# A change to a kernel

A Trainium2 kernel in raw Bass. Each change is traced through the code before it is run; then its result is given, and at the end why.

## The inputs

From the reference program:

~~~python
D_MODEL = 1024
BATCH = 1
SEQ = 1024
DEPTH = 1
N_MEM = 256
Q_BLOCK = 128
RMS_EPS = 1e-6
NEG_INF = -1e30
ROPE_THETA = 10000.0
POS_OFFSET_MAX = 1024
DIFF_HEADS = 8
DIFF_HALF_DIM = 32
DIFF_V_DIM = 2 * DIFF_HALF_DIM
DIFF_QK_WIDTH = DIFF_HEADS * 2 * DIFF_HALF_DIM
DIFF_WIDTH = DIFF_HEADS * DIFF_V_DIM
MLA_HEADS = 8
MLA_Q_RANK = 256
MLA_KV_RANK = 128
MLA_NOPE_DIM = 64
MLA_ROPE_DIM = 32
MLA_QK_DIM = MLA_NOPE_DIM + MLA_ROPE_DIM
MLA_V_DIM = 64
MLA_WIDTH = MLA_HEADS * MLA_V_DIM
MIX_WIDTH = DIFF_WIDTH + MLA_WIDTH
IN_SPLITS = (DIFF_QK_WIDTH,
             2 * DIFF_QK_WIDTH,
             2 * DIFF_QK_WIDTH + DIFF_WIDTH,
             2 * DIFF_QK_WIDTH + DIFF_WIDTH + MLA_Q_RANK,
             2 * DIFF_QK_WIDTH + DIFF_WIDTH + MLA_Q_RANK + MLA_KV_RANK)
IN_PROJ_WIDTH = IN_SPLITS[-1] + MLA_ROPE_DIM
MEM_HEADS = 4
MEM_HEAD_DIM = 128
MEM_WIDTH = MEM_HEADS * MEM_HEAD_DIM
N_GROUPS = 4
EXPERTS_PER_GROUP = 8
N_EXPERTS = N_GROUPS * EXPERTS_PER_GROUP
def setup_inputs(seed=0):
    out = dict(first_inputs(seed))
    for name, value in second_inputs(seed + 1).items():
        if name != "x":
            out[name + "_2"] = value
    return out
def setup_inputs(seed=0):
    import zlib
    import numpy as np
    out = dict(_drawn_inputs(seed))
    spreads = {}
    factors = {'diff_lambda_k2': 7.369,
     'norm_cross_g': 5.804,
     'norm_mem_g': 4.333,
     'b_group_router': 11.488,
     'b_expert_router': 3.342,
     'fox_q_gain_2': 7.179,
     'fox_k_gain_2': 8.0,
     'mlstm_i_bias_2': 200.0,
     'mlstm_h_gain_2': 4.057,
     'swa_q_gain_2': 8.0,
     'swa_k_gain_2': 8.0,
     'swa_sinks_2': 200.0,
     'rel_bias_2': 3.206}
    for name, (base, spread) in spreads.items():
        noise = np.random.default_rng([zlib.crc32(name.encode()), seed]).standard_normal(out[name].shape)
        drawn = base * np.exp(spread * noise) if base else spread * noise
        out[name] = jnp.asarray(drawn.astype(out[name].dtype))
    for name, factor in factors.items():
        out[name] = (out[name] * factor).astype(out[name].dtype)
    return out
~~~

## The kernel

This version passes the check below. Parts that the changes do not touch are left out, as marked.

~~~python
from contextlib import ExitStack
import numpy as np
import concourse.bass as bass
from concourse import mybir
F32 = mybir.dt.float32
F32R = mybir.dt.float32r
I32 = mybir.dt.int32
U32 = mybir.dt.uint32
ALU = mybir.AluOpType
ACT = mybir.ActivationFunctionType
AX = mybir.AxisListType.X
P = 128
S = 1024
D = 1024
ST = S // P
KD = D // P
HALF = 512
EPS = 1e-6
NEG = -1e30
DIFF_HEADS, DIFF_HALF, DIFF_V = 8, 32, 64
DIFF_QK = DIFF_HEADS * 2 * DIFF_HALF
DIFF_W = DIFF_HEADS * DIFF_V
MLA_HEADS, MLA_QR, MLA_KVR, NOPE, ROPE, MLA_V = 8, 256, 128, 64, 32, 64
MLA_QK = NOPE + ROPE
# ... lines 25 to 41 left out
HD = 64
C_FQ, C_FF, C_CU, C_MQ, C_MI, C_MO, C_SQ = 0, 768, 772, 1540, 2308, 2316, 2572
C_FV, C_MV, C_SV, C_GATES = 512, 2052, 3212, 3340
D_FF = 2816
FFC = D_FF // P
HALF_FF = FFC // 2
HID_A11, HID_S1, HID_S2, HID_S3, HID_A12, HID_A22, HID_S4 = range(7)
# ... lines 49 to 78 left out
class Core:
    def __init__(self, nc, ctx, dram, out, scratch):
        self.nc, self.ctx, self.dram, self.out = nc, ctx, dram, out
        self.scratch = scratch
        self.chains, self.names = {}, {}
        sb = self.sb
        self.banks = [[ctx.enter_context(nc.semaphore(f"bank{n}_{i}")) for i in range(SEMS)] for n in range(2)]
        self.bank, self.taken = 0, 0
        self.soft = {n: ctx.enter_context(nc.semaphore(n)) for n in (
            "rows_gathered0", "rows_gathered1", *(f"outputs_gathered{b}" for b in range(4)),
            *(f"spare_weights{s}" for s in range(RAW + RAW_DOWN)))}
        self.heads_in = [ctx.enter_context(nc.semaphore(f"first_mixer_heads_in{b}")) for b in range(2)]
        self.query_turns = ctx.enter_context(nc.semaphore("query_turns"))
        self.memory_in = ctx.enter_context(nc.semaphore("memory_rows_in"))
        self.memory_kv_in = [ctx.enter_context(nc.semaphore(f"memory_kv_in{n}")) for n in range(4)]
        self.memory_out_in = ctx.enter_context(nc.semaphore("memory_out_in"))
        self.memory_steps = {n: ctx.enter_context(nc.semaphore(f"memory_{n}")) for n in (
            "squares", "means", "roots", "rstds", "scales", "turns", "gained")}
        self.odd_rows_kept = ctx.enter_context(nc.semaphore("odd_rows_kept"))
        self.row_weights_in = [ctx.enter_context(nc.semaphore(f"row_weights_in{b}")) for b in range(2)]
        self.expert_highs = ctx.enter_context(nc.semaphore("expert_up_highs"))
# ... lines 100 to 105 stand in the diff
            self.down_parts = pair(self, "moe_down_ws", [P, 2 * D], overlaid)
        self.X = sb("X", [P, ST, D])
        self.x_spilled = ctx.enter_context(nc.semaphore("x_spilled"))
        self.x_reloaded = ctx.enter_context(nc.semaphore("x_reloaded"))
        self.ident = sb("ident", [P, P])
# ... lines 111 to 117 left out
        for e in ("dve", "act", "pool"):
            self.chains[e] = Chain(ctx.enter_context(nc.semaphore(f"{e}_own")))
# ... lines 120 to 122 left out
    def sb(self, name, shape, dt=F32, ctx=None):
        return (ctx or self.ctx).enter_context(self.nc.sbuf_tensor(self.unused(name), shape, dt))
# ... lines 125 to 131 left out
    def sems(self, phase, names):
        n = len(names.split())
        got = self.banks[self.bank][self.taken:self.taken + n]
        assert len(got) == n, phase
        self.taken += n
        return got
# ... lines 138 to 147 left out
def pair(k, name, shape, ctx):
    return k.sb(f"{name}_high", shape, F32R, ctx), k.sb(f"{name}_low", shape, F32R, ctx)
def add_product(nc, out, w, x, start, stop):
    if not isinstance(w, tuple):
        return nc.tensor.matmul(out, w, x, start=start, stop=stop)
    nc.tensor.matmul(out, w[0], x[0], start=start, stop=False)
    nc.tensor.matmul(out, w[0], x[1], start=False, stop=False)
    return nc.tensor.matmul(out, w[1], x[0], start=False, stop=stop)
def part(x, *index):
    return tuple(t[index] for t in x) if isinstance(x, tuple) else x[index]
# ... lines 158 to 185 left out
    steps(0, per_round, before=False, own=True)
# ... lines 187 to 189 left out
    steps(rounds, max(lag for lag, _ in stages), before=True, own=False)
def norm_turn(k, phase, X, tiles, gain, HT, rows_out=None, rows_gain=None, save=None):
    nc = k.nc
    pairs = tiles // 2
    with k.phase() as ctx:
# ... lines 195 to 198 left out
        plain = [tile[:].rearrange("p (c s) -> p c s", s=P) for tile in junk]
# ... lines 200 to 203 left out
        even_squares, odd_squares, mean_ready, root_ready, rstd_ready, scaled_ready, turns, stored, kept0, kept1, highs, lows0, lows1, passed = k.sems(
            phase, "even_squares odd_squares mean_ready root_ready rstd_ready scaled_ready turns stored kept0 kept1 highs lows0 lows1 passed")
        kept, lows = (kept0, kept1), (lows0, lows1)
        block = ctx.enter_context(nc.Block())
# ... lines 208 to 310 left out
def project_rows(k, phase, w, n_chunks, src, kc, dest, scale=1.0, gain=None, tokens=S, low=None, column_scale=None):
    nc = k.nc
    to_dram = not isinstance(dest, tuple)
    with k.phase() as ctx:
# ... lines 315 to 319 left out
        acc = [k.ps(f"{phase}_acc{b}", [P, max(tokens, HALF)], ctx) for b in range(2)]
        if gain is not None:
            square = k.sb(f"{phase}_square", [P, S], ctx=ctx)
            norm = k.sb(f"{phase}_norm", [P, S], ctx=ctx)
            sums = k.ps(f"{phase}_sums", [P, S], ctx)
            squared, summed, meaned, rooted = k.sems(phase, "squared summed meaned rooted")
        w_in0, w_in1, products, split, passed, evacuated, stored0, stored1, highs = k.sems(
            phase, "w_in0 w_in1 products split passed evacuated stored0 stored1 highs")
        stores = 1 if low is None else 2
        w_in, stored = (w_in0, w_in1), (stored0, stored1)
        block = ctx.enter_context(nc.Block())
# ... lines 331 to 340 left out
        def _(sp):
            def load(j, b, r):
                if paired:
                    sp.wait_ge(split, 2 * j + 2)
                else:
                    sp.wait_ge(products, j + 1)
                sp.dma_start(raw[b][:, :, :], w_view[:, :, bass.ds(j * P, P)]).then_inc(w_in[b], 16)
# ... lines 348 to 450 left out
def project_tokens(k, phase, loads, n_cols, src, kc, dest, tiles=ST):
    nc = k.nc
    pieces = [(c, min(HALF, n_cols - c)) for c in range(0, n_cols, HALF)]
    with k.phase() as ctx:
        weights = k.sb(f"{phase}_w", [P, kc, n_cols], ctx=ctx)
        tokens = [k.sb(f"{phase}_tokens{b}", [P, kc, P], ctx=ctx) for b in range(2)]
        acc = [k.ps(f"{phase}_acc{b}", [P, 2 * HALF], ctx) for b in range(2)]
        w_in, copied, products, evacuated, passed = k.sems(phase, "w_in copied products evacuated passed")
        block = ctx.enter_context(nc.Block())
# ... lines 460 to 503 left out
def project_values(k, phase, loads, n_cols, src, places, spare=None):
# ... lines 505 to 512 left out
        acc = [k.ps(f"{phase}_acc{b}", [P, count, HALF], ctx) for b in range(2)]
        w_in0, w_in1, w_in2, w_in3, highs, lows, products, evacuated = k.sems(
            phase, "w_in0 w_in1 w_in2 w_in3 highs lows products evacuated")
        w_in = (w_in0, w_in1, w_in2, w_in3)
        block = ctx.enter_context(nc.Block())
# ... lines 518 to 554 left out
def project_residual(k, phase, w, src, kc, split_src=False):
    nc = k.nc
    with k.phase() as ctx:
# ... lines 558 to 563 left out
        rows = [k.sb(f"{phase}_rows{b}", [P, S], ctx=ctx) for b in range(2)]
        acc = [k.ps(f"{phase}_acc{b}", [P, S], ctx) for b in range(2)]
        turned = [k.ps(f"{phase}_turned{b}", [P, ST, P], ctx) for b in range(2)]
        w_in0, w_in1, products, split, src_split, passed, evacuated, turns, added = k.sems(
            phase, "w_in0 w_in1 products split src_split passed evacuated turns added")
        w_in = (w_in0, w_in1)
        block = ctx.enter_context(nc.Block())
# ... lines 571 to 638 left out
def first_tokens(k, H, vd):
    nc = k.nc
    with k.phase() as ctx:
# ... lines 642 to 645 left out
        plain = k.sb("ft_plain", [P, KD, P], ctx=ctx)
# ... lines 647 to 651 left out
        acc = [k.ps(f"ft_acc{b}", [P, DIFF_W], ctx) for b in range(2)]
# ... lines 653 to 660 left out
        block = ctx.enter_context(nc.Block())
# ... lines 662 to 862 left out
def first_rows(k, H, vm, heads):
    nc = k.nc
    N, N_LATENT, KPE, FIRST_DIFF, HEADS_BEHIND = 12, 3, 3, 4, 5
    scale = MLA_QK ** -0.5
    with k.phase() as ctx:
# ... lines 868 to 887 left out
        acc = [k.ps(f"fr_acc{b}", [P, S], ctx) for b in range(2)]
# ... lines 889 to 896 left out
        w_loaded, stored, q_stored = (w_in0, w_in1), (stored0, stored1), (q_stored0, q_stored1)
        block = ctx.enter_context(nc.Block())
# ... lines 899 to 909 left out
        def _(sp):
            def load(j):
                if j >= 2:
                    sp.wait_ge(lows, j - 1)
                into = raw[j % 2]
                if j == KPE:
                    pieces = ((0, COL_KPE, ROPE), (ROPE, COL_KPE + half, half), (ROPE + half, COL_KPE, half))
                else:
                    pieces = ((0, COL_CQ + j * P if j < N_LATENT else (j - FIRST_DIFF) * P, P),)
                for at, col, n in pieces:
                    sp.dma_start(into[:, :, at:at + n], w_view[:, :, col:col + n]).then_inc(w_loaded[j % 2], 16)
# ... lines 921 to 978 left out
        def _(pe):
# ... lines 980 to 1017 left out
            for j in range(N):
# ... lines 1019 to 1021 left out
                rows = 2 * ROPE if j == KPE else P
# ... lines 1023 to 1183 left out
def twin_heads(k, H):
# ... lines 1185 to 1189 left out
    def load(sp, h):
        b = h % 2
        sp.dma_start(lq[b][1][0:MLA_QK, :].bitcast(F32), k.scratch["qm"][h * MLA_QK:(h + 1) * MLA_QK, :]).then_inc(k.heads_in[b], 16)
        sp.dma_start(lk[b][1][0:NOPE, :].bitcast(F32), k.scratch["km"][h * NOPE:(h + 1) * NOPE, :]).then_inc(k.heads_in[b], 16)
        sp.dma_start(lk[b][1][NOPE:MLA_QK, :].bitcast(F32), k.scratch["kpe"]).then_inc(k.heads_in[b], 16)
        for tiles, col, sources in ((dq[b], 0, (high, high, low)), (dk[b], DIFF_QK, (high, low, high))):
            for m in range(2):
                for row, src in enumerate(sources):
                    at = col + h * HD + m * DIFF_HALF
                    sp.dma_start(tiles[m][row * DIFF_HALF:(row + 1) * DIFF_HALF, :].bitcast(F32),
                                 src[at:at + DIFF_HALF, :]).then_inc(k.heads_in[b], 16)
    return dq, dk, lq, lk, load
def twin_attention(k, heads, vd, vm, mix):
    nc = k.nc
    N = DIFF_HEADS * ST
    with k.phase() as ctx:
        dq, dk, lq, lk, load = heads
# ... lines 1207 to 1212 left out
        sums = k.sb("twin_sums", [P, 3, 2, ST], ctx=ctx)
# ... lines 1214 to 1218 left out
        products, shifted, diff_exps, latent_exps, weighed, mixed, turns, copied, values, inverted, scaled, first_highs, first_lows, latent_highs, latent_lows = k.sems(
            "twin", "products shifted diff_exps latent_exps weighed mixed turns copied values inverted scaled first_highs first_lows latent_highs latent_lows")
        block = ctx.enter_context(nc.Block())
# ... lines 1222 to 1415 left out
        rows = [k.sb(f"mix_rows{n}", [P, D], ctx=ctx) for n in range(2)]
# ... lines 1417 to 1424 left out
        acc = k.ps("mix_acc", [P, D], ctx)
# ... lines 1426 to 1437 left out
        block = ctx.enter_context(nc.Block())
# ... lines 1439 to 1738 left out
def first_mixer(k):
    with ExitStack() as ctx:
# ... lines 1741 to 1747 left out
        H = pair(k, "mix_h", [P, KD, S], ctx)
# ... lines 1749 to 1753 left out
def memory_tiles(k, qt, mem_t, gained, memory, logits):
# ... lines 1755 to 1757 left out
    with k.phase() as ctx:
# ... lines 1759 to 1774 left out
        acc = k.ps("cross_acc", [P, D], ctx)
# ... lines 1776 to 1785 left out
        kept = (kept0, k.odd_rows_kept)
        block = ctx.enter_context(nc.Block())
# ... lines 1788 to 1808 left out
                    sp.dma_start(k.scratch["x_rows"][tile_cols(t), :], k.X[:, t, :]).then_inc(k.x_spilled, 16)
# ... lines 1810 to 2033 left out
        (loaded,) = k.sems("load", "loaded")
        block = ctx.enter_context(nc.Block())
# ... lines 2036 to 2043 left out
        sb = lambda name, shape, dt=F32: k.sb(f"route_{name}", shape, dt, ctx=ctx)
# ... lines 2045 to 2055 left out
        both, before = sb("both", [P, ST, E]), sb("before", [P, ST + 1, E])
# ... lines 2057 to 2075 left out
        block = ctx.enter_context(nc.Block())
# ... lines 2077 to 2220 left out
def run_experts(k, slot_of_block, spare_rows, rows, raw, raw_down, first_up, load_main):
    nc = k.nc
    N = len(SEQUENCE)
    with k.phase() as ctx:
# ... lines 2225 to 2227 left out
        hidden = k.sb("moe_hidden", [P, 2, P], ctx=ctx)
# ... lines 2229 to 2234 left out
        down = k.ps("moe_down", [P, D], ctx)
# ... lines 2236 to 2239 left out
        stored, up_highs, up_lows = (stored0, stored1), k.expert_highs, k.expert_lows
        gathered = (k.soft["rows_gathered0"], k.soft["rows_gathered1"])
        over_in = [k.soft[f"spare_weights{s}"] for s in range(RAW + RAW_DOWN)]
        block = ctx.enter_context(nc.Block())
# ... lines 2244 to 2436 left out
def expert_layer(k, logits, slots, weights):
    nc = k.nc
    with ExitStack() as ctx:
        spare_rows = k.sb("spare_rows", [P, N_SPARE], U32, ctx=ctx)
        slot_of_block = k.sb("slot_of_block", [P, N_BLOCKS], U32, ctx=ctx)
        with ExitStack() as weighing:
# ... lines 2443 to 2450 left out
            rows = [k.sb(f"moe_rows{b}", [P, D], ctx=weighing) for b in range(2)]
# ... lines 2452 to 2459 left out
def mixer_rows(k, HT, vm, biases, sinks, spare, raw):
    nc = k.nc
    H, B, W2 = 4, 32, 3 * P
    w_in = k.dram["w_in_2"][0]
    normed, plain, sigmoid = "normed", "plain", "sigmoid"
# ... lines 2465 to 2469 left out
    N = len(chunks)
    N_NORMED = 9
    with k.phase() as ctx:
# ... lines 2473 to 2481 left out
        rows = k.sb("wb_rows", [8, W2], ctx=ctx)
# ... lines 2483 to 2488 left out
        acc = [k.ps(f"pr_acc{b}", [P, S], ctx) for b in range(2)]
        sums = k.ps("pr_sums", [P, S], ctx)
# ... lines 2491 to 2498 left out
        w_loaded, stored = k.row_weights_in, (stored0, stored1)
        block = ctx.enter_context(nc.Block())
# ... lines 2501 to 2514 left out
        def _(sp):
            def load(j):
                sp.wait_ge(lows, j - 1)
                col = chunks[j][1]
                sp.dma_start(raw[j % 2][:, :, :], w_view[:, :, col:col + P]).then_inc(w_loaded[j % 2], 16)
# ... lines 2520 to 2751 left out
def t5_buckets(n):
    exact, most, buckets = 16, 128, 32
    out = []
    for d in range(n):
        if d < exact:
            out.append(d)
        else:
# ... lines 2759 to 2773 stand in the diff
        b11, b12, b21, b22 = (k.X[:, c, s] for c, s in ((lo, first), (lo, second), (hi, first), (hi, second)))
# ... lines 2775 to 2783 stand in the diff
        moving = (part(HT, slice(None), lo, first), t_pair[0], part(HT, slice(None), hi, first), t_pair[1],
                  part(HT, slice(None), hi, second), t_pair[2], t_pair[3])
        order = [GATE1, GATE2, UPSUM, SUM2, SUM4, SUM3, UP2, *range(7, 7 * FFC)]
        freed_by = {UPSUM: 6, GATE2: 1, SUM2: 2, SUM4: 4, SUM3: 5, UP2: 7}
        def chunk_of(f):
            return f // 2 + f % 2 * HALF_FF
        def rows_of(operand, c):
            return hidden[(operand * HALF_FF + c) * P:(operand * HALF_FF + c + 1) * P, :]
        def block_of(f, a):
            return raw[f % 2][:, a // 2, (lo, hi)[a % 2], :]
        def turn(q):
            return order.index(q) + 1
        def source(q):
            f, i = divmod(q, 7)
            if i in (GATE1, GATE2, UP2):
                return block_of(f, {GATE1: 0, GATE2: 1, UP2: 3}[i])
            return sums[{UPSUM: 0, SUM2: 1, SUM4: 2, SUM3: 3}[i]][:, :, :]
        @block.sync
        def _(sp):
            def load(f):
                if f >= 2:
                    sp.wait_ge(w_lows, 7 * (f - 2) + 7)
                for m in range(2):
                    sp.dma_start(raw[f % 2][:, m, :, :], views[m][:, :, chunk_of(f) * P:(chunk_of(f) + 1) * P]).then_inc(w_in[f % 2], 16)
            load(1)
            for f in range(FFC):
                if f + 2 < FFC:
                    load(f + 2)
                c, even, odd = f // 2, stage[0], stage[1]
# ... lines 2813 to 2819 stand in the diff
                    sp.dma_start(rows_of(HID_A12, c), odd[3]).then_inc(out1, 16)
                    for n, (operand, tile, stored) in enumerate(((HID_S1, odd[1], out1), (HID_S3, even[1], out_s),
                                                                 (HID_S2, odd[0], out1), (HID_S4, even[2], out_s))):
                        sp.wait_ge(mixes, 4 * c + n + 1)
                        sp.dma_start(rows_of(operand, c), tile).then_inc(stored, 16)
                if f == FFC - 6:
                    sp.wait_ge(t_lows, 4)
                    sp.wait_ge(out_a, 16 * len(early[1]))
                    for n, tile in enumerate(early[0]):
                        sp.dma_start(tile, w_next[n * P:(n + 1) * P, 0:HALF]).then_inc(next_in, 16)
                    for n, tile in enumerate(early[1]):
                        sp.dma_start(tile, rows_of(HID_A11, n)).then_inc(next_in, 16)
            sp.wait_ge(next_in, 16 * (len(early[0]) + len(early[1])))
# ... lines 2833 to 2854 left out
        def _(act):
# ... lines 2856 to 2858 left out
            def high(q):
# ... lines 2860 to 2866 left out
                nc.scalar.activation(w[q % RING][0][:, :, :], source(q), ACT.Copy).then_inc(w_highs, 1)
            def behind(q):
                f, i = divmod(q, 7)
                if i == GATE1:
# ... lines 2871 to 2876 left out
                    if f >= 2 and f % 2 == 0:
                        act.wait_ge(hids, 2 * (f - 2) + 2)
                    if f >= 2 and f % 2 == 1:
                        act.wait_ge(out1, 64 * (f // 2))
                    nc.scalar.activation(tile_of(f, 0), bank_at(f, i), ACT.Copy).then_inc(v1s, 1)
                if i == GATE2:
                    act.wait_ge(combos, 7 * f + 1)
                    nc.scalar.activation(tile_of(f, 3), tile_of(f, 3), ACT.Silu).then_inc(silu1s, 1)
# ... lines 2885 to 2890 stand in the diff
            high(UPSUM)
            high_t(2, t2, t_pair[1])
            high(SUM2)
            behind(GATE1)
            high(SUM4)
            high_t(1, t3, t_pair[2])
            high(SUM3)
            high_t(3, t4, t_pair[3])
            high(UP2)
            high(7)
            high(8)
            for q in range(2, 7 * FFC):
# ... lines 2903 to 2908 stand in the diff
                nc.vector.tensor_tensor(out, a, b, ALU.subtract).then_inc(sem, 1)
            def low_t(at, plain, dest):
                dve.wait_ge(t_highs, at)
                subtract(dest[1][:, :, :], plain, dest[0][:, :, :], t_lows)
            def add_up():
                dve.wait_ge(k.up_weights_in, 32)
                nc.vector.tensor_tensor(sums[0][:, :, :], block_of(0, 2), block_of(0, 3), ALU.add).then_inc(w_sums, 1)
            def sum_2():
                dve.wait_ge(w_sums, 1)
                subtract(sums[1][:, :, :], sums[0][:, :, :], block_of(0, 0), w_sums)
            def sum_4():
                dve.wait_ge(w_sums, 2)
                subtract(sums[2][:, :, :], block_of(0, 1), sums[1][:, :, :], w_sums)
            def sum_3():
                subtract(sums[3][:, :, :], block_of(0, 0), block_of(0, 2), w_sums)
            def low(q):
                dve.wait_ge(w_highs, turn(q))
                subtract(w[q % RING][1][:, :, :], source(q), w[q % RING][0][:, :, :], w_lows)
            def mix_halves(f):
                c, (s2, s1, a22, a12), (_, s3, a21, a11) = f // 2, stage[1], stage[0]
                dve.wait_ge(hids, 2 * f + 2)
                nc.vector.tensor_tensor(s1, a21, a22, ALU.add).then_inc(mixes, 1)
                subtract(s3, a11, a21, mixes)
                dve.wait_ge(mixes, 4 * c + 2)
                subtract(s2, s1, a11, mixes)
                dve.wait_ge(mixes, 4 * c + 3)
                subtract(a21, a12, s2, mixes)
            def behind(q):
# ... lines 2937 to 2939 left out
                u, up2, c2, s1 = (tile_of(f, n) for n in range(4))
# ... lines 2941 to 2943 left out
                if i == GATE2:
                    dve.wait_ge(v1s, f + 1)
                    if f >= 2 and f % 2 == 0:
                        dve.wait_ge(out_a, 16 * (f // 2))
                    if f >= 2 and f % 2 == 1:
                        dve.wait_ge(out1, 64 * (f // 2))
                    add(s1, u, GATE2, 1)
                if i == SUM2:
                    if f >= 2 and f % 2 == 0:
                        dve.wait_ge(out_s, 32 * (f // 2))
# ... lines 2954 to 2957 left out
                if i == SUM3:
                    add(u, u, SUM3, 5)
                    add(up2, u, UPSUM, 6)
                    dve.wait_ge(silu2s, f + 1)
                    nc.vector.tensor_tensor(c2, c2, up2, ALU.mult).then_inc(hids, 1)
                if i == UP2:
                    nc.vector.tensor_tensor(u, u, bank_at(f, i), ALU.subtract).then_inc(combos, 1)
# ... lines 2965 to 2972 stand in the diff
                (oc, ot), (ac, at), (bc, bt) = (((lo, last_first), (lo, last_second), (lo, last_first)),
                                                ((lo, last_second), (hi, last_second), (lo, last_second)),
                                                ((hi, last_second), (hi, last_second), (lo, last_first)),
                                                ((hi, last_first), (hi, last_second), (hi, last_first)))[n]
# ... lines 2977 to 2986 left out
            low_t(1, t1, t_pair[0])
            low(UPSUM)
            sum_2()
            low_t(2, t2, t_pair[1])
# ... lines 2991 to 2993 left out
            low_t(3, t3, t_pair[2])
            sum_3()
            low(SUM3)
            low_t(4, t4, t_pair[3])
            low(UP2)
            low(7)
            low(8)
            for q in range(2, 7 * FFC):
# ... lines 3002 to 3007 stand in the diff
            for f in range(1, FFC):
                pool.wait_ge(w_in[f % 2], 32 * (f // 2) + 32)
                pool.wait_ge(w_lows, turn(7 * (f - 1) + UPSUM))
                nc.gpsimd.tensor_tensor(sums[0][:, :, :], block_of(f, 2), block_of(f, 3), ALU.add).then_inc(w_sums, 1)
                pool.wait_ge(w_lows, turn(7 * (f - 1) + SUM2))
                pool.wait_ge(w_sums, 4 * f + 1)
                nc.gpsimd.tensor_tensor(sums[1][:, :, :], sums[0][:, :, :], block_of(f, 0), ALU.subtract).then_inc(w_sums, 1)
                pool.wait_ge(w_lows, turn(7 * (f - 1) + SUM4))
                pool.wait_ge(w_sums, 4 * f + 2)
                nc.gpsimd.tensor_tensor(sums[2][:, :, :], block_of(f, 1), sums[1][:, :, :], ALU.subtract).then_inc(w_sums, 1)
                pool.wait_ge(w_lows, turn(7 * (f - 1) + SUM3))
                nc.gpsimd.tensor_tensor(sums[3][:, :, :], block_of(f, 0), block_of(f, 2), ALU.subtract).then_inc(w_sums, 1)
def gated_attention(k, HT, v2, vm, biases, sinks, fox_y, ml_y, swa_y):
    nc = k.nc
    HEADS, N = 4, SLOTS
    U = 2 * 4 * KD
    PRODUCTS = U * KD
    with k.phase() as ctx:
# ... lines 3026 to 3035 left out
        sums = k.sb("ga_sums", [P, 2, ST], ctx=ctx)
# ... lines 3037 to 3053 left out
        head_in, row_in, stored = (head_in0, head_in1), (row_in0, row_in1), (stored0, stored1)
        block = ctx.enter_context(nc.Block())
        plain = k.scratch["plain"]
# ... lines 3057 to 3190 left out
        def _(pe):
            def score(n):
# ... lines 3193 to 3196 left out
                if kind_of(n) == "lstm":
                    width, key, rows, own, other = S - t * P, t * P, HD, k_of(n), q_of(n)
                else:
                    width, key, own, other = chunks_of(n) * P, first(n) * P, q_of(n), k_of(n)
                    rows = HD + 2 if kind_of(n) == "fox" else HD
# ... lines 3202 to 3237 left out
            def turn_rows(i):
                kind, rows, _, c, q, _, ready = y_groups[i]
# ... lines 3240 to 3346 left out
        def _(dve):
# ... lines 3348 to 3383 left out
            def scale_head(g):
# ... lines 3385 to 3391 left out
                rows = rows_a if g < 12 else rows_b
# ... lines 3393 to 3475 left out
def merge_branches(k, branches, merged, HT, w_next, next_raw):
    nc = k.nc
    RING, NB = 6, len(branches)
    with k.phase() as ctx:
        y_pair = [part(HT, slice(None), b, slice(None)) for b in range(4)] + [part(pair(k, f"mb_y{b}", [P, S], ctx), slice(None)) for b in range(4, RING)]
        w_pair = [part(HT, slice(None), 4 + b, slice(None)) for b in range(4)] + [part(pair(k, f"mb_w{b}", [P, D], ctx), slice(None)) for b in range(4, RING)]
        spare = k.sb("mb_spare", [P, KD, S], ctx=ctx)
# ... lines 3483 to 3491 left out
        block = ctx.enter_context(nc.Block())
# ... lines 3493 to 3567 left out
        def _(dve):
            def low_parts(q):
                n, c = chunks[q]
                dve.wait_ge(w_highs, q + 1)
                nc.vector.tensor_tensor(w_pair[q % RING][1], raw[q % 4], w_pair[q % RING][0], ALU.subtract).then_inc(w_lows, 1)
                dve.wait_ge(y_highs, q + 1)
                nc.vector.tensor_tensor(y_pair[q % RING][1], branches[n][1][:, c, :], y_pair[q % RING][0],
                                        ALU.subtract).then_inc(y_lows, 1)
# ... lines 3576 to 3592 left out
def mixer_tokens(k, slots, weights, HT, v2, vm, x_rows, spare, first_raw, next_raw):
    nc = k.nc
    W = 5 * P
    with k.phase() as ctx:
# ... lines 3597 to 3599 left out
        rows = [[spare[3][:, 2 * c + b, :] for b in range(2)] for c in range(2)]
        junk, plain = spare[0][:, 0, :], spare[0][:, 1, :].rearrange("p (c s) -> p c s", s=P)
# ... lines 3602 to 3604 left out
        acc = [k.ps(f"mt_acc{b}", [P, 2, HALF], ctx) for b in range(2)]
# ... lines 3606 to 3611 left out
        block = ctx.enter_context(nc.Block())
# ... lines 3613 to 3618 left out
        def _(sp):
            def load(c):
                if c >= 4:
                    sp.wait_ge(w_lows, c - 3)
                for view, at, n in views:
                    sp.dma_start(raw[c % 4][:, at:at + n], view[:, c, :]).then_inc(w_in[c % 4], 16)
# ... lines 3625 to 3820 left out
def merged_residual(k, merged, w, x_rows, gain, H, spare, up_first):
    nc = k.nc
    PART = 4
    with k.phase() as ctx:
# ... lines 3825 to 3828 left out
        acc = [k.ps(f"mr_acc{n}", [P, D], ctx) for n in range(2)]
# ... lines 3830 to 3834 left out
        w_in, x_in, kept = (w_in0, w_in1, w_in2, w_in3), (x_in0, x_in1, x_in2), (kept0, kept1, kept2)
        block = ctx.enter_context(nc.Block())
# ... lines 3837 to 4001 left out
def second_mixer(k, slots, weights, HT, up_first):
    nc = k.nc
    w_in = k.dram["w_in_2"][0]
    H = 4
    x_rows = k.scratch["x_rows"].rearrange("(t p) d -> p t d", p=P)
    with ExitStack() as ctx:
# ... lines 4008 to 4011 left out
        with ExitStack() as inner:
# ... lines 4013 to 4019 left out
            with ExitStack() as projecting:
# ... lines 4021 to 4023 left out
                mixer_tokens(k, slots, weights, HT, v2, vm, x_rows, (fox_y, conv_y, ml_y, swa_y), first_raw, raw)
                mixer_rows(k, HT, vm, biases, sinks, (fox_y, ml_y, swa_y), raw)
            gated_attention(k, HT, v2, vm, biases, sinks, fox_y, ml_y, swa_y)
        spare = [y[:, c, :] for y, chunks in ((fox_y, 2), (ml_y, 2), (swa_y, 4)) for c in range(chunks)]
        w_merge = k.dram["w_merge_out_2"][0]
        merge_branches(k, [("w_fox_out_2", fox_y, 2, 0), ("w_mlstm_out_2", ml_y, 2, 2), ("w_swa_out_2", swa_y, 4, 3),
                           ("w_conv_out_2", conv_y, 2, 1)], k.X, HT, w_merge, spare[0:4])
        merged_residual(k, k.X, w_merge, x_rows, k.gain("ffn_norm_2"), HT, spare, up_first)
def store(k, view, tile):
    nc = k.nc
    with k.phase() as ctx:
        (stored,) = k.sems("store", "stored")
        block = ctx.enter_context(nc.Block())
        @block.sync
        def _(sp):
            sp.dma_start(view, tile).then_inc(stored, 16)
            sp.wait_ge(stored, 16)
# ... lines 4041 to 4051 stand in the diff
    fresh = {A11_B11: B11, S1_T1: B12, S2_T2: B22, A12_B21: B21}
    C11, C12, C21, C22, TOTAL = range(5)
    into = {A11_B11: (C11,), S1_T1: (C12, C22), S2_T2: (TOTAL, C12), S3_T3: (TOTAL, C21, C22), A12_B21: (C11,),
            A22_T4: (C21,), S4_B22: (C12,)}
    N = 7 * C
# ... lines 4057 to 4101 stand in the diff
                    if at >= WAYS:
                        sp.wait_ge(*used(*fetched[at - WAYS]))
                    b = fresh[n]
                    sp.dma_start(W[:, b, c, :], w_view[:, b // 2, b % 2, c, :]).then_inc(w_in[at % WAYS], 16)
                for half, start in enumerate((6, C + 4)):
# ... lines 4107 to 4116 stand in the diff
                for t in range(TILES):
# ... lines 4118 to 4137 stand in the diff
                    act.wait_ge(products, C)
                    nc.scalar.activation(total[:, c - 5, :], acc[0][c - 5][:], ACT.Copy).then_inc(copied, 1)
                if j == 5 * C:
                    store(S3_T3, C22)
                if j == 6 * C:
                    store(A12_B21, C11)
            store(A22_T4, C21)
            store(S4_B22, C12)
            act.wait_ge(stored, 16 * 4 * TILES)
        @block.tensor
# ... lines 4148 to 4171 stand in the diff
                    dve.wait_ge(*fetch_count(n, c))
                if n == S1_T1:
                    dve.wait_ge(firsts, EARLY)
# ... lines 4175 to 4185 stand in the diff
                if t == 0 and n < 2:
                    dve.wait_ge(x_in[n], 16 * TILES)
                if n == 6 and t < TILES - 1:
                    dve.wait_ge(tiles_done, t + 1)
                else:
                    dve.wait_ge(products, C * (n + 1))
                for b in into[n]:
                    if n == A11_B11:
                        dve.wait_ge(copied, t + 1)
                    if n == S2_T2 and b == TOTAL:
                        dve.wait_ge(added, add_count(A11_B11, t, C11))
                    if n == S3_T3 and b == TOTAL:
                        dve.wait_ge(added, add_count(S2_T2, t, TOTAL))
                    if n in (S2_T2, S3_T3) and b != TOTAL:
                        dve.wait_ge(added, add_count(n, t, TOTAL))
                    priors = [m for m in range(n) if b in into[m] and b != TOTAL]
                    if priors:
                        dve.wait_ge(added, add_count(priors[-1], t, b))
                    x, more = out_tile(b, t), acc[n % 2][t][:]
                    if n == A11_B11 or n in (S2_T2, S3_T3) and b != TOTAL:
# ... lines 4206 to 4212 stand in the diff
                        add_blocks(m, d)
                low_parts(j)
                if n >= 1 and 5 <= c < 5 + TILES:
                    add_tile(n - 1, c - 5)
            for t in range(TILES):
                add_tile(6, t)
def dump(k, tile):
    nc = k.nc
    with k.phase() as ctx:
        (stored,) = k.sems("dump", "stored")
        block = ctx.enter_context(nc.Block())
        @block.sync
        def _(sp):
            sp.dma_start(k.out.rearrange("a (t p) d -> p (a t) d", p=P), tile[:, :, :]).then_inc(stored, 16)
            sp.wait_ge(stored, 16)
def program(nc, dram, out):
    with ExitStack() as ctx:
        scratch = {name: nc.dram_tensor(f"scratch_{name}", shape, F32, kind="Internal").ap() for name, shape in (
# ... lines 4231 to 4243 left out
        H = pair(k, "second_h", [P, KD, S], None)
        up_first = k.sb("up_raw0", [P, 2, KD, P])
# ... lines 4246 to 4248 left out
    dram = {}
    for name, a in inputs.items():
        dram[name] = nc.dram_tensor(f"in_{name}_dram", a.shape, mybir.dt.from_np(a.dtype), kind="ExternalInput").ap()
# ... lines 4252 to 4262 left out
~~~

## The check

Each version is built for the chip and then run in the instruction-level simulator with its race detector on. The run must end, and the outputs must be finite and agree with the reference within bounds. A version can fail by a data race, a semaphore race, a deadlock, NaN or inf, wrong values, a read of memory that it has not written, or a refusal by the build. The simulator fills memory that was never written with NaN and refuses most reads of bytes that still belong to an earlier tile.

## Change 1, to the kernel above

~~~diff
--- before.py
+++ after.py
@@ -100,6 +100,7 @@
         self.expert_lows = ctx.enter_context(nc.semaphore("expert_up_lows"))
         self.up_weights_in = ctx.enter_context(nc.semaphore("up_weights_in"))
         self.halves_out = [ctx.enter_context(nc.semaphore(f"halves_out_{n}")) for n in ("first", "sums", "second")]
+        self.down_in = ctx.enter_context(nc.semaphore("down_in"))
         self.raw_in = [ctx.enter_context(nc.semaphore(f"expert_weights_in{s}")) for s in range(RAW + RAW_DOWN)]
         with ExitStack() as overlaid:
             self.sb("x_first_half", [P, ST // 2, D], ctx=overlaid)
@@ -2759,15 +2760,16 @@
             large = exact + int(np.log(d / exact) / np.log(most / exact) * (buckets - exact))
             out.append(min(large, buckets - 1))
     return out
-def swiglu_up(k, hidden, HT, w_next, early, up_first):
+def swiglu_up(k, hidden, HT, w_next, early, up_first, ready):
     nc = k.nc
     RING, BANKS, LEAD, PART = 8, 8, 6, KD // 2
     GATE1, UPSUM, GATE2, SUM2, SUM4, SUM3, UP2 = range(7)
     with k.phase() as ctx:
         raw = [up_first, k.sb("up_raw1", [P, 2, KD, P], ctx=ctx)]
         sums = [k.sb(f"up_sum{n}", [P, PART, P], ctx=ctx) for n in range(4)]
+        t_pair = [pair(k, f"up_t{n}", [P, PART, HALF], ctx) for n in range(2)]
         w = [pair(k, f"up_w{n}", [P, PART, P], ctx) for n in range(RING)]
-        t_pair = [pair(k, f"up_t{n}", [P, PART, HALF], ctx) for n in range(3)]
+        t_pair.append(pair(k, "up_t2", [P, PART, HALF], ctx))
         t_pair.append(part(HT, slice(None), slice(0, PART), slice(HALF, S)))
         bank = [k.ps(f"up_bank{n}", [P, HALF], ctx) for n in range(BANKS)]
         lo, hi, first, second = slice(0, PART), slice(PART, KD), slice(0, HALF), slice(HALF, S)
@@ -2775,9 +2777,10 @@
         t1, t2, t3, t4 = b11, b22, b12, b21
         stage = [[k.X[:, c, s] for c in range(PART)] for s in (first, second)]
         (w_in1, w_sums, w_highs, w_lows, t_sums, t_highs, t_lows, products, v1s, silu1s, silu2s,
-         combos, hids, mixes, next_in) = k.sems(
+         combos, hids, mixes, ready_highs) = k.sems(
             "up", "w_in1 w_sums w_highs w_lows t_sums t_highs t_lows products v1s silu1s silu2s "
-            "combos hids mixes next_in")
+            "combos hids mixes ready_highs")
+        next_in = k.down_in
         w_in, (out_a, out_s, out1) = (k.up_weights_in, w_in1), k.halves_out
         block = ctx.enter_context(nc.Block())
         views = [k.dram[name][0].rearrange("(c p) n -> p c n", p=P) for name in ("w_gate_2", "w_up_2")]
@@ -2813,7 +2816,7 @@
                 if f % 2 == 0:
                     sp.wait_ge(hids, 2 * f + 2)
                     sp.dma_start(rows_of(HID_A11, c), even[3]).then_inc(out_a, 16)
-                else:
+                elif f < FFC - 1:
                     sp.wait_ge(hids, 2 * f + 1)
                     sp.dma_start(rows_of(HID_A22, c), odd[2]).then_inc(out1, 16)
                     sp.wait_ge(hids, 2 * f + 2)
@@ -2885,6 +2888,12 @@
                 if i == SUM4:
                     act.wait_ge(combos, 7 * f + 4)
                     nc.scalar.activation(tile_of(f, 2), tile_of(f, 2), ACT.Silu).then_inc(silu2s, 1)
+            def high_ready(n):
+                rows, block = early[1][n], early[0][n]
+                act.wait_ge(next_in, 16 * (len(early[0]) + len(early[1])))
+                act.wait_ge(products, 7 * FFC - 6 + 2 * n)
+                nc.scalar.activation(ready[2 * n][0][:], rows, ACT.Copy).then_inc(ready_highs, 1)
+                nc.scalar.activation(ready[2 * n + 1][0][:], block, ACT.Copy).then_inc(ready_highs, 1)
             high(GATE1)
             high(GATE2)
             high_t(0, t1, t_pair[0])
@@ -2903,6 +2912,8 @@
                 behind(q)
                 if q + LEAD + 1 < 7 * FFC:
                     high(q + LEAD + 1)
+                if q in (7 * FFC - 6, 7 * FFC - 4):
+                    high_ready((q - 7 * FFC + 6) // 2)
         @block.vector
         def _(dve):
             def subtract(out, a, b, sem):
@@ -2965,8 +2976,12 @@
                     dve.wait_ge(combos, 7 * f + 7)
                     dve.wait_ge(silu1s, f + 1)
                     nc.vector.tensor_tensor(s1, s1, u, ALU.mult).then_inc(hids, 1)
-                    if f % 2 == 1:
+                    if f % 2 == 1 and f < FFC - 1:
                         mix_halves(f)
+            def low_ready(n):
+                for m, plain in ((2 * n, early[1][n]), (2 * n + 1, early[0][n])):
+                    dve.wait_ge(ready_highs, m + 1)
+                    nc.vector.tensor_tensor(ready[m][1][:], plain, ready[m][0][:], ALU.subtract)
             last_first, last_second = slice(HALF - P, HALF), slice(S - P, S)
             def last_sum(n):
                 x = k.X
@@ -3002,6 +3017,8 @@
                 behind(q)
                 if q + LEAD + 1 < 7 * FFC:
                     low(q + LEAD + 1)
+                if q in (7 * FFC - 5, 7 * FFC - 3):
+                    low_ready((q - 7 * FFC + 5) // 2)
         @block.gpsimd
         def _(pool):
             pool.wait_ge(w_sums, 4)
@@ -4041,11 +4058,14 @@
 def swiglu(k, H, up_first):
     x_rows = k.scratch["x_rows"].rearrange("(t p) d -> p t d", p=P)
     early = [[k.X[:, at + n // 2, n % 2 * HALF:(n % 2 + 1) * HALF] for n in range(4)] for at in (6, 4)]
-    swiglu_up(k, k.scratch["hidden"], H, k.dram["w_down_2"][0], early, up_first)
-    project_down(k, k.dram["w_down_2"][0], k.scratch["hidden"], x_rows, k.out.rearrange("a (t p) d -> p (a t) d", p=P), H, early, up_first)
-def project_down(k, w, hidden_rows, saved, out, spare, early, kept):
+    with ExitStack() as ahead:
+        k.sb("up_below", [P, 12 * KD * P], ctx=ahead)
+        ready = [pair(k, f"down_ready{n}", [P, HALF], ahead) for n in range(8)][2:6]
+    swiglu_up(k, k.scratch["hidden"], H, k.dram["w_down_2"][0], early, up_first, ready)
+    project_down(k, k.dram["w_down_2"][0], k.scratch["hidden"], x_rows, k.out.rearrange("a (t p) d -> p (a t) d", p=P), H, early, up_first, ready)
+def project_down(k, w, hidden_rows, saved, out, spare, early, kept, ready):
     nc = k.nc
-    C, RING, WAYS, EARLY, TILES = HALF_FF, 6, 4, 4, ST // 2
+    C, RING, WAYS, EARLY, READY, TILES = HALF_FF, 6, 4, 4, 2, ST // 2
     B11, B12, B21, B22 = range(4)
     A11_B11, S1_T1, S2_T2, S3_T3, A12_B21, A22_T4, S4_B22 = range(7)
     source_of = {A11_B11: B11, S1_T1: B12, S2_T2: B12, S3_T3: B11, A12_B21: B21, A22_T4: B12, S4_B22: B22}
@@ -4057,45 +4077,52 @@
     with k.phase() as ctx:
         W = k.sb("down_blocks", [P, 4, C, HALF], ctx=ctx)
         raw = [k.sb(f"down_rows{b}", [P, HALF], ctx=ctx) for b in range(RING)]
-        w_pair = [part(spare, slice(None), b, slice(0, HALF)) for b in range(RING)]
-        h_pair = [part(spare, slice(None), b, slice(HALF, S)) for b in range(RING)]
+        w_spare = [part(spare, slice(None), b, slice(0, HALF)) for b in range(RING)]
+        h_spare = [part(spare, slice(None), b, slice(HALF, S)) for b in range(RING)]
         total = kept[:, :, :, :].rearrange("p m c n -> p (m c n)").rearrange("p (t n) -> p t n", n=HALF)
         acc = [[k.ps(f"down_acc{n}_{t}", [P, HALF], ctx) for t in range(TILES)] for n in range(2)]
         names = [f"w_in{b}" for b in range(WAYS)] + [f"h_in{b}" for b in range(RING)]
         arrived = k.sems("down", " ".join(names))
         w_in, h_in = arrived[0:WAYS], arrived[WAYS:]
-        (x_in0, x_in1, w_highs, w_lows, h_highs, h_lows, sums, firsts, products, tiles_done, copied, added, stored) = k.sems(
-            "down", "x_in0 x_in1 w_highs w_lows h_highs h_lows sums firsts products tiles_done copied added stored")
+        (x_in0, x_in1, w_highs, w_lows, h_highs, h_lows, sums, firsts, products, tiles_done, copied, added, stored,
+         mixes) = k.sems("down", "x_in0 x_in1 w_highs w_lows h_highs h_lows sums firsts products tiles_done copied added "
+                         "stored mixes")
         x_in = (x_in0, x_in1)
         block = ctx.enter_context(nc.Block())
         w_view = w.rearrange("(i c p) (j n) -> p i j c n", p=P, c=C, n=HALF)
         early_w, early_h = early
         fetched = [(n, c) for n in range(7) if n in fresh for c in range(C)][EARLY:]
+        def w_pair(j):
+            return part(ready[2 * j + 1], slice(None)) if j < READY else w_spare[j % RING]
+        def h_pair(j):
+            return part(ready[2 * j], slice(None)) if j < READY else h_spare[j % RING]
+        def split_count(j):
+            return j + 1 - READY
         def fetch_count(n, c):
             at = fetched.index((n, c))
             return w_in[at % WAYS], 16 * (at // WAYS + 1)
         def used(n, c):
-            return (w_highs, n * C + c + 1) if n in (A11_B11, A12_B21) else (sums, C * (n - S1_T1) + c + 1)
+            return (w_highs, split_count(n * C + c)) if n in (A11_B11, A12_B21) else (sums, C * (n - S1_T1) + c + 1)
         def rows_of(j):
             return early_h[j] if j < EARLY else raw[j % RING][:]
         def block_of(j):
             return early_w[j] if j < EARLY else W[:, source_of[j // C], j % C, :]
         def out_tile(b, t):
             return total[:, t, :] if b == TOTAL else k.X[:, b // 2 * TILES + t, b % 2 * HALF:(b % 2 + 1) * HALF]
+        even, odd = ([k.X[:, c, s] for c in range(4)] for s in (slice(0, HALF), slice(HALF, S)))
         order = [(n, t, b) for n in range(7) for t in range(TILES) for b in into[n]]
         def add_count(n, t, b):
             return order.index((n, t, b)) + 1
         @block.sync
         def _(sp):
             out_a, out_s, out1 = k.halves_out
-            sp.wait_ge(out_a, 16 * C)
-            for j in range(EARLY, N):
+            def load(j):
                 n, c = divmod(j, C)
                 if j == 6:
                     sp.wait_ge(out_s, 32 * C)
                     sp.wait_ge(out1, 64 * C)
                 if j >= EARLY + RING:
-                    sp.wait_ge(h_lows, j - RING + 1)
+                    sp.wait_ge(h_lows, split_count(j - RING))
                 sp.dma_start(raw[j % RING][:], hidden_rows[j * P:(j + 1) * P, :]).then_inc(h_in[j % RING], 16)
                 if n in fresh:
                     at = fetched.index((n, c))
@@ -4107,10 +4134,23 @@
                     if start <= j < start + TILES:
                         if half and j == start:
                             sp.wait_ge(firsts, EARLY)
-                            sp.wait_ge(w_lows, EARLY)
-                            sp.wait_ge(h_lows, EARLY)
+                            sp.wait_ge(w_lows, EARLY - READY)
+                            sp.wait_ge(h_lows, EARLY - READY)
                         t = half * TILES + j - start
                         sp.dma_start(k.X[:, t, :], saved[:, t, :]).then_inc(x_in[half], 16)
+            def rows_at(operand):
+                return hidden_rows[(operand * C + C - 1) * P:(operand * C + C) * P, :]
+            sp.wait_ge(out_a, 16 * C)
+            for j in range(EARLY, EARLY + 2):
+                load(j)
+            sp.dma_start(rows_at(HID_A22), odd[2]).then_inc(out1, 16)
+            sp.dma_start(rows_at(HID_A12), odd[3]).then_inc(out1, 16)
+            for n, (operand, tile, kept_at) in enumerate(((HID_S1, odd[1], out1), (HID_S3, even[1], out_s),
+                                                          (HID_S2, odd[0], out1), (HID_S4, even[2], out_s))):
+                sp.wait_ge(mixes, n + 1)
+                sp.dma_start(rows_at(operand), tile).then_inc(kept_at, 16)
+            for j in range(EARLY + 2, N):
+                load(j)
         @block.scalar
         def _(act):
             def store(n, b):
@@ -4118,20 +4158,20 @@
                     act.wait_ge(added, add_count(n, t, b))
                     at = b // 2 * TILES + t
                     act.dma_start(out[:, at, b % 2 * HALF:(b % 2 + 1) * HALF], out_tile(b, t)).then_inc(stored, 16)
-            for j in range(N):
+            for j in range(READY, N):
                 n, c = divmod(j, C)
                 if j >= EARLY:
                     act.wait_ge(h_in[j % RING], 16 * len(range(j % RING if j % RING >= EARLY else j % RING + RING, j + 1, RING)))
-                if j >= RING:
+                if j >= READY + RING:
                     act.wait_ge(products, j - RING + 1)
-                nc.scalar.activation(h_pair[j % RING][0], rows_of(j), ACT.Copy).then_inc(h_highs, 1)
+                nc.scalar.activation(h_pair(j)[0], rows_of(j), ACT.Copy).then_inc(h_highs, 1)
                 if n in (A11_B11, A12_B21) and j >= EARLY:
                     act.wait_ge(*fetch_count(n, c))
                 if n in (S1_T1, S2_T2, S3_T3):
                     act.wait_ge(sums, C * (n - S1_T1) + c + 1)
                 if n == A22_T4:
                     act.wait_ge(sums, 3 * C + c + 1)
-                nc.scalar.activation(w_pair[j % RING][0], block_of(j), ACT.Copy).then_inc(w_highs, 1)
+                nc.scalar.activation(w_pair(j)[0], block_of(j), ACT.Copy).then_inc(w_highs, 1)
                 if EARLY <= j < 2 * EARLY:
                     nc.scalar.activation(W[:, B11, j - EARLY, :], early_w[j - EARLY], ACT.Copy).then_inc(firsts, 1)
                 if n == 1 and 5 <= c < 5 + TILES:
@@ -4148,24 +4188,25 @@
         def _(pe):
             for j in range(N):
                 n, c = divmod(j, C)
-                pe.wait_ge(h_lows, j + 1)
-                pe.wait_ge(w_lows, j + 1)
+                if j >= READY:
+                    pe.wait_ge(h_lows, split_count(j))
+                    pe.wait_ge(w_lows, split_count(j))
                 for t in range(TILES):
                     if c == 0 and n >= 2:
                         last_read = {S2_T2: TOTAL, S3_T3: TOTAL}.get(n - 2, into[n - 2][-1])
                         pe.wait_ge(*((copied, t + 1) if n == 2 else (added, add_count(n - 2, t, last_read))))
-                    last = add_product(nc, acc[n % 2][t][:], part(h_pair[j % RING], slice(None), slice(t * P, (t + 1) * P)),
-                                       w_pair[j % RING], c == 0, c == C - 1)
+                    last = add_product(nc, acc[n % 2][t][:], part(h_pair(j), slice(None), slice(t * P, (t + 1) * P)),
+                                       w_pair(j), c == 0, c == C - 1)
                     if j == N - 1 and t < TILES - 1:
                         last.then_inc(tiles_done, 1)
                 last.then_inc(products, 1)
         @block.vector
         def _(dve):
             def low_parts(j):
-                dve.wait_ge(h_highs, j + 1)
-                nc.vector.tensor_tensor(h_pair[j % RING][1], rows_of(j), h_pair[j % RING][0], ALU.subtract).then_inc(h_lows, 1)
-                dve.wait_ge(w_highs, j + 1)
-                nc.vector.tensor_tensor(w_pair[j % RING][1], block_of(j), w_pair[j % RING][0], ALU.subtract).then_inc(w_lows, 1)
+                dve.wait_ge(h_highs, split_count(j))
+                nc.vector.tensor_tensor(h_pair(j)[1], rows_of(j), h_pair(j)[0], ALU.subtract).then_inc(h_lows, 1)
+                dve.wait_ge(w_highs, split_count(j))
+                nc.vector.tensor_tensor(w_pair(j)[1], block_of(j), w_pair(j)[0], ALU.subtract).then_inc(w_lows, 1)
             def add_blocks(n, c):
                 to, a, b = {S1_T1: (B12, B12, B11), S2_T2: (B12, B22, B12), S3_T3: (B11, B12, B11), A22_T4: (B12, B12, B21)}[n]
                 if n in fresh:
@@ -4175,11 +4216,11 @@
                 if n == S1_T1 and c >= EARLY:
                     dve.wait_ge(*fetch_count(A11_B11, c))
                 if n == S2_T2:
-                    dve.wait_ge(w_lows, S1_T1 * C + c + 1)
+                    dve.wait_ge(w_lows, split_count(S1_T1 * C + c))
                 if n == S3_T3:
                     dve.wait_ge(sums, C * (S2_T2 - S1_T1) + c + 1)
                 if n == A22_T4:
-                    dve.wait_ge(w_lows, S2_T2 * C + c + 1)
+                    dve.wait_ge(w_lows, split_count(S2_T2 * C + c))
                     dve.wait_ge(*fetch_count(A12_B21, c))
                 nc.vector.tensor_tensor(W[:, to, c, :], W[:, a, c, :], W[:, b, c, :], ALU.subtract).then_inc(sums, 1)
             def add_tile(n, t):
@@ -4206,7 +4247,18 @@
                         more = total[:, t, :]
                     nc.vector.tensor_tensor(x, x, more, ALU.subtract if n == A22_T4 else ALU.add).then_inc(added, 1)
             summed = [(n, c) for n in (S1_T1, S2_T2, S3_T3, A22_T4) for c in range(C)]
-            for j in range(N):
+            def mix_halves():
+                (s2, s1, a22, a12), (_, s3, a21, a11) = odd, even
+                nc.vector.tensor_tensor(s1, a21, a22, ALU.add).then_inc(mixes, 1)
+                nc.vector.tensor_tensor(s3, a11, a21, ALU.subtract).then_inc(mixes, 1)
+                dve.wait_ge(mixes, 2)
+                nc.vector.tensor_tensor(s2, s1, a11, ALU.subtract).then_inc(mixes, 1)
+                dve.wait_ge(mixes, 3)
+                nc.vector.tensor_tensor(a21, a12, s2, ALU.subtract).then_inc(mixes, 1)
+            for j in range(READY, EARLY):
+                low_parts(j)
+            mix_halves()
+            for j in range(EARLY, N):
                 n, c = divmod(j, C)
                 for m, d in summed:
                     if j == m * C + d - 2:
~~~

### Trace

1. Hunks in order.
- `Core` gains the persistent semaphore `down_in`.
- `swiglu_up` gains `ready`, allocates `t_pair[2]` after `w`, swaps bank semaphore `next_in` for `ready_highs`, and sets `next_in = k.down_in`.
- SP: the odd-half stores are skipped for f = FFC-1 = 21.
- ACT: `high_ready` after q = 148 and 150. DVE: no `mix_halves` at f = 21, and `low_ready` after q = 149 and 151.
- `swiglu`: allocates and frees `up_below` and eight `down_ready` pairs, keeping [2:6].
- `project_down`: j = 0, 1 read `ready`; counts shift by `split_count`; the last half-mix and its six stores move here, with one new semaphore `mixes`.

2. Where does `ready` lie? In floats per partition, `up_below` is 12*8*128 = 12288. In `swiglu_up`, `up_raw1` is 2048, four sums are 2048, and two `t_pair` pairs are 8192, together 12288. The `w` pairs follow, 1024 per pair, the same size as a `down_ready` pair. With stack allocation from one starting point, ready[m] is `w[m+2]`, high on high and low on low. The move of `up_t0` and `up_t1` ahead of `w` makes this match. The peak of the `ahead` stack is 20480, below the phase's own total, so space does not grow.

3. Is `w[2..5]` idle when `high_ready` writes it? There are 7*22 = 154 products, and slot = q % 8. Slots 2 and 3 are last used by q = 146 and 147, slots 4 and 5 by 148 and 149. `act.wait_ge(products, 7 * FFC - 6 + 2 * n)` gives 148 and 150, which cover q up to 147 and up to 149. The Trainium skill's TensorE page states that MATMULs complete in program order, so the count covers the earlier readers. The last `high` is issued at q = 146 for q = 153, in slot 1. DVE's earlier reads and low writes precede those products through `w_lows`. The slots are idle.

4. Are the sources present? `early` is filled by eight DMAs at f = 16, and ACT waits for `next_in` at 16*8 = 128, the full total. DVE follows through `ready_highs`, m+1 = 1 to 4, in the order rows, block, rows, block on both sides. Readers in `project_down` take h from ready[2j] and w from ready[2j+1], which agrees. Activation into F32R and subtraction with SBUF operands of [128, 512] are forms the kernel already uses.

5. Can ACT and DVE block each other at the end of `swiglu_up`? ACT: q = 148, `high_ready(0)`, behind(149), behind(150), `high_ready(1)`, behind(151). DVE: behind(149), `low_ready(0)`, behind(150), behind(151), `low_ready(1)`. `high_ready(0)` needs product 148, whose operands were split earlier and whose bank was freed by the combine of product 140. ACT's 149 needs `combos` 7*21+1, which DVE makes before `low_ready(0)`. `high_ready(1)` needs 150 products, with banks freed by 142. ACT's 151 needs `combos` 7*21+4, belonging to DVE work before `low_ready(1)`; DVE's later wait on `silu2s` follows ACT's 151. No cycle appears in the printed lines.

6. Does skipping f = 21 starve a wait? ACT and DVE wait for `out1` at 64*(21//2) = 640; stores for c = 0..9 give 4*16*10 = 640. SP at f = 20 still waits for hids 42 and stores A11 of c = 10. `project_down` later needs out_a 176, out_s 352 and out1 704: its six stores add 64 to out1 and 32 to out_s, giving 640+64 and 320+32. These match.

7. Does the delayed mix see correct tiles? `even` and `odd` are the same slices as `stage`. At f = 20 and 21, X[:, 0..3] retains a11 = even[3], a21 = even[2], a22 = odd[2], a12 = odd[3]. Overwritten s1 and s2 lie in odd[1], odd[0], whose stores for c = 9 were covered by 640; s3 in even[1] and s4 in even[2] by `out_s` 320 at f = 20. The in-place write of a21 waits for mixes 3. `hids` 43 and 44 now have no waiter in their phase; their ordering relies on the phase exit, whose lines are left out. The same exit must order `low_ready`, which has no increment, before PE. Nothing printed shows it failing.

8. The six new stores: `rows_at` gives (operand*11 + 10)*128, the former row for c = 10. A22 and A12 need no mix; S1, S3, S2 and S4 wait for 1 to 4, in the order of the DVE increments. load(4) and load(5) read only A11 rows, after out_a 176. load(6) waits for both totals before it reads more and overwrites X[:, 0]. All stores have then read X, and SP has seen mixes 4, so DVE's reads have ended too. SP's waits need DVE only after low_parts(2) and (3), which need ACT alone. No deadlock there.

9. Does W overwrite `ready` too early? W blocks are 512 floats; ready covers 14336 to 18432, that is blocks 28..35: B21 c = 6..10 and B22 c = 0..2. The early fetches and the `firsts` copies go to blocks 0..10, then B12 to 11..21. The first write to ready is B22 c = 0 at j = 22. load(22) waits for h_lows split_count(16) = 15, so the h subtraction of low_parts(16) is done; ACT's high for 16 waited for products 11. PE's j = 0 and 1 are long finished. The suspicion closes.

10. Shifted counts: the first split is j = 2, count 1; split_count(2) = 1. At j = 10, the raw slot waits for h_lows 3, splits 2..4, covering j = 4. At the last j = 76 PE waits for 75, all the splits. Ring slots 0 and 1 are first used at j = 6 and 7, so no product wait is due; j = 8 waits for products 3, covering j = 2. At j = 15, the reload of X[:, 4] waits for firsts 4 and two lows of each kind, which cover j = 2 and 3; earlier readers of `early` belong to the prior phase.

11. DVE's summed loop starts with m*C+d-2 = 9, so starting at j = 4 loses nothing. S2's wait on split_count(11 + c) = 10 + c is the low of j = 11 + c. `up` keeps 15 bank semaphores; `down` goes from 23 to 24, and `SEMS` is left out, so the total cannot be formed.

12. Weighing: no certain fault was found. Remaining risks are the unseen bank size and phase exit. The riskiest access is the fetch of B22 over `ready`, closed by `sp.wait_ge(h_lows, split_count(j - RING))` with ACT's products wait. The forecast is a pass.

Verdict before the run: it passes the check (chance of passing: 83 in 100).

### Result

The version passed the check. It also gave the right result on a Trainium2 chip.

## Why change 1 passed

A near version failed with a data race:

~~~text
RaceCondition: Single-core race (core 0)
READ(up_t1_high) without proper synchronization with prior op WRITE(down_ready2_high) which is Activation instruction #1934, but this READ is only synchronized with Activation instructions through #1930.
Prior Instruction I-27277 : ACT Activation wait:S[bank1_7]>=148 out=[dt.float32r@down_ready2_high_set:[[512, 128], [1, 512]]] in=[dt.float32@X_set+4096:[[8192, 128], [1, 512]], 0, 1, 0] func=ActivationFunctionType.Copy  update:S[bank1_14]++1
[cut]
~~~

From that version to this one:

~~~diff
--- before.py
+++ after.py
@@ -4060,5 +4060,5 @@
     early = [[k.X[:, at + n // 2, n % 2 * HALF:(n % 2 + 1) * HALF] for n in range(4)] for at in (6, 4)]
     with ExitStack() as ahead:
-        k.sb("up_below", [P, 12 * KD * P // 2], ctx=ahead)
+        k.sb("up_below", [P, 12 * KD * P], ctx=ahead)
         ready = [pair(k, f"down_ready{n}", [P, HALF], ahead) for n in range(8)][2:6]
     swiglu_up(k, k.scratch["hidden"], H, k.dram["w_down_2"][0], early, up_first, ready)
~~~

The place most likely to break is where `ready` lies, because it is written by name while `swiglu_up` still runs on other names for the same bytes. In floats per partition, `up_raw1` takes 2048, the sums 2048 and two `t_pair` pairs 8192, in total 12288. That is the size of `k.sb("up_below", [P, 12 * KD * P], ctx=ahead)`. With stack allocation, `ready` therefore falls on `w[2]` to `w[5]`. Their last products are q = 146 to 149, and `act.wait_ge(products, 7 * FFC - 6 + 2 * n)`, at 148 and 150, covers them.

With `// 2` the base is 6144, so `down_ready2` starts at 6144 + 2048 = 8192, where `up_t1_high` starts. The message names that pair: a read of `up_t1_high` against the copy into `down_ready2_high` after `wait:S[bank1_7]>=148`. `t_pair[1]` is the moving operand of SUM2, so product q = 150 still needs it; it is likely the cut reader, and a count of 148 does not cover it.

The rule, from code and message: a tile that ACT or DVE writes over another needs a wait, an explicit drain or a barrier covering the last reader and the last writer of whatever lies beneath. The TensorE page supplies the in-order completion of matmuls that lets one count cover all earlier products.

The trace in hindsight. The forecast was right. Steps 2 and 3 decided it: the 12288 floats that place `ready` on `w[2]` to `w[5]`, and the counts 148 and 150 against last uses 146 to 149. Step 2 rested on stack allocation, which the near version's message supports, since the computed 8192 meets `up_t1_high`. Step 5 rested partly on left-out combine lines, step 7 on the left-out phase exit, step 11 on the unprinted `SEMS`; the pass settles these for the build and the simulator, and the chip gave the right result. Step 12 named the `B22` fetch as riskiest, while the near version failed at the place where `ready` lies in `swiglu_up`.

To carry over. When a change keeps a tile at a fixed place beneath another phase's stack, add up the sizes below it, name the tile that it covers, and check the wait before the first write against that tile's last reader.
